# A change to a kernel

A Trainium2 kernel in raw Bass. Each change is traced through the code before it is run; then its result is given, and at the end why.

## The inputs

From the reference program:

~~~python
D_MODEL = 1024
BATCH = 1
SEQ = 512
DEPTH = 2
HEAD_DIM = 64
ATTN_HEADS = 8
ATTN_KV_HEADS = 2
ATTN_GROUP = ATTN_HEADS // ATTN_KV_HEADS
WINDOW = 128
ATTN_BLOCK = 128
ROPE_THETA = 10000.0
RET_HEADS = 4
RET_DK = 64
RET_DV = 64
RET_CHUNK = 128
GLA_HEADS = 4
GLA_DK = 32
GLA_DV = 64
GLA_CHUNK = 64
GLA_GATE_RANK = 16
GLA_GATE_NORMALIZER = 16.0
EPS = 1e-6
ATTN_W = ATTN_HEADS * HEAD_DIM
RET_W = RET_HEADS * RET_DV
GLA_W = GLA_HEADS * GLA_DV
D_MIX = ATTN_W + RET_W + GLA_W
IN_SIZES = (
    ATTN_HEADS * HEAD_DIM, ATTN_KV_HEADS * HEAD_DIM, ATTN_KV_HEADS * HEAD_DIM, ATTN_W,
    RET_HEADS * RET_DK, RET_HEADS * RET_DK, RET_HEADS * RET_DV, RET_W,
    GLA_HEADS * GLA_DK, GLA_HEADS * GLA_DK, GLA_HEADS * GLA_DV, GLA_W,
    GLA_GATE_RANK,
)
D_IN = sum(IN_SIZES)
IN_SPLITS = [int(s) for s in np.cumsum(IN_SIZES)[:-1]]
Q_BLOCK = 128
LN_EPS = 1e-5
RMS_EPS = 1e-5
N_BUCKETS = 32
MAX_DISTANCE = 2048
N_BIAS_COLS = 16
A_HEADS = 4
A_QK = 64
A_V = 128
D_V = 64
def setup_inputs(seed=0):
    out = dict(first_inputs(seed))
    for name, value in second_inputs(seed + 1).items():
        if name != "x":
            out[name + "_2"] = value
    return out
def setup_inputs(seed=0):
    import zlib
    import numpy as np
    out = dict(_drawn_inputs(seed))
    spreads = {}
    factors = {'pre_norm_gain': 3.238,
     'post_norm_gain': 5.763,
     'attn_sinks': 8.0,
     'gla_gate_b': 8.0,
     'gla_norm_gain': 7.901,
     'ev_lambda_2': 3.077,
     'ev_subln_2': 8.0,
     'od_cmp_pe_2': 7.821,
     'od_q_norm_2': 8.0,
     'od_kv_norm_2': 8.0,
     'ffn_conv_b_2': 8.0}
    for name, (base, spread) in spreads.items():
        noise = np.random.default_rng([zlib.crc32(name.encode()), seed]).standard_normal(out[name].shape)
        drawn = base * np.exp(spread * noise) if base else spread * noise
        out[name] = jnp.asarray(drawn.astype(out[name].dtype))
    for name, factor in factors.items():
        out[name] = (out[name] * factor).astype(out[name].dtype)
    return out
~~~

## The kernel

This version passes the check below. Parts that the changes do not touch are left out, as marked.

~~~python
from contextlib import ExitStack
import numpy as np
import concourse.bass as bass
from concourse import mybir
F32 = mybir.dt.float32
F32R = mybir.dt.float32r
I32 = mybir.dt.int32
ACT = mybir.ActivationFunctionType
ALU = mybir.AluOpType
AX = mybir.AxisListType
P = 128
T = 512
B = 128
# ... lines 14 to 82 left out
class Side:
    def __init__(self):
        self.given, self.taken, self.last = {}, {}, None
# ... lines 86 to 88 left out
    def signals(self, sem, n=1):
        self.given[id(sem)] = self.given.get(id(sem), 0) + n
        self.last = (sem, self.given[id(sem)])
        return sem
    def after(self, sem, n=1):
        self.taken[id(sem)] = self.taken.get(id(sem), 0) + n
        return self.taken[id(sem)]
# ... lines 96 to 102 left out
def build(nc, io, cst, out, stop=None):
    ctx = ExitStack()
    with ctx:
# ... lines 106 to 116 left out
        S = sb("S", [2, WIDEST])
# ... lines 118 to 130 left out
        for halves, at in ((WHI, 0), (WLO, 2 * TILE)):
# ... lines 132 to 134 left out
        MROPE = sb("MROPE", [2, T])
        MATS = sb("MATS", [8, P])
        SMALL = sb("SMALL", [1000])
# ... lines 138 to 151 left out
        TINY = sb("TINY", [160])
        RS_WIDE = sb("RS", [576])
        RS = RS_WIDE[:, 0:T]
        PS = ctx.enter_context(nc.psum_tensor("PS", [P, 8, T], F32))
        SCR = nc.dram_tensor("bias_vectors", [16, VEC_LEN], F32, kind="Internal").ap()
        IDN, STACK, ROT32, ONES_D, ONES_64, ONES_128, ONES_384, ONES_256 = (MATS[:, i, :] for i in range(8))
        EPS6, EPS5, ONE = TINY[:, 0:1], TINY[:, 1:2], TINY[:, 2:3]
        FREQ, LATE = TINY[:, 4:6], TINY[:, 6:7]
        UNIT_MAX = [TINY[:, c:c + 8] for c in (56, 152, 104)]
# ... lines 161 to 189 left out
        BFULL8 = BIAS[:, :].rearrange("p (h x) -> p h x", h=8)
        TABLE = SMALL[0:33, 0:16]
        GWB = [SMALL[:, 32 + 128 * l:160 + 128 * l] for l in range(LAYERS)]
        LAMP = SMALL[:, 600:856]
        CAUSAL = SMALL[:, 0:512]
        KCB = Z[:, 30, 0:124]
# ... lines 196 to 201 stand in the diff
        SQM2 = STAT[:, 2:5:2, :]
        MEAN_PS, MSQ_PS = PS[:, 4, :], PS[:, 5, :]
        RT = S[:, 1, 512:1024]
        NORM_SQ, NORM_RS = Z[:, 20:25, :], Z[:, 25:27, :]
        HALVES = [STAT[:, i, :] for i in range(4)]
        GPAD = S[:, 0, 0:1032].rearrange("p (a t) -> p a t", a=2)
# ... lines 208 to 239 left out
        SE += [RS_WIDE if at is None else spare(f"SEODD{i}", at, [SE_WIDTH[UNIT_BLOCKS[i % 4]]]) for i, at in enumerate(SE_AT)]
# ... lines 241 to 243 left out
        def sem(name):
            return ctx.enter_context(nc.semaphore(name))
        pe_step, act_step, dve_step = sem("pe_step"), sem("act_step"), sem("dve_step")
        pe_met, act_met, dve_met = sem("pe_met"), sem("act_met"), sem("dve_met")
        const_in, x_in, table_out, bias_in, stored = (sem(n) for n in ("const_in", "x_in", "table_out", "bias_in", "stored"))
        sum_ready, mean_ready, msq_ready, mean_sq, var_ready, row_ready, sq_taken = (
            sem(n) for n in ("sum_ready", "mean_ready", "msq_ready", "mean_sq", "var_ready", "row_ready", "sq_taken"))
        mod_dve = sem("mod_dve")
        first_in, rows_in, c_ready = sem("first_in"), sem("rows_in"), sem("c_ready")
        loaded = [sem(f"loaded{i}") for i in range(SLOTS)]
        mod_loaded = [sem(f"mod_loaded{k}") for k in range(KD)]
        mod_used, mod_rows, mod_columns, hot_in, pos_in, mats_in, mod_rows_dve, mod_added = (
            sem(n) for n in ("mod_used", "mod_rows", "mod_columns", "hot_in", "pos_in", "mats_in", "mod_rows_dve", "mod_added"))
        w_hi, w_split, w_used, hi_ready, lo_ready = (sem(n) for n in ("w_hi", "w_split", "w_used", "hi_ready", "lo_ready"))
        acc_ready, acc_free_act, acc_free_dve = sem("acc_ready"), sem("acc_free_act"), sem("acc_free_dve")
        at_scores, at_scaled, at_exp, at_probs, at_turned, at_turn_free, at_values, at_mixed = (
            sem(f"at_{n}") for n in ("scores", "scaled", "exp", "probs", "turned", "turn_free", "values", "mixed"))
        sq_ready, sq_used, rstd_ready, normed = sem("sq_ready"), sem("sq_used"), sem("rstd_ready"), sem("normed")
        sub_sums, sub_rstd, sub_spread = sem("sub_sums"), sem("sub_rstd"), sem("sub_spread")
        halves_used, gates_open, x_shifted = sem("halves_used"), sem("gates_open"), sem("x_shifted")
        gla_to_act, gla_to_pe, gla_act = sem("gla_to_act"), sem("gla_to_pe"), sem("gla_act")
        keys_to_exp, keys_exp, keys_ready = (sem(n) for n in ("keys_to_exp", "keys_exp", "keys_ready"))
        swa_scores, swa_scaled, swa_exp, swa_recip, swa_probs, swa_turned, swa_turn_free, swa_values, swa_mixed = (
            sem(f"swa_{n}") for n in ("scores", "scaled", "exp", "recip", "probs", "turned", "turn_free", "values", "mixed"))
        ret_scores, ret_masked, ret_values, ret_mixed = (sem(f"ret_{n}") for n in ("scores", "masked", "values", "mixed"))
        gla_far, gla_far_free, gla_own, gla_near, gla_weighed, gla_values, gla_mixed, gla_sums = (
            sem(f"gla_{n}") for n in ("far", "far_free", "own", "near", "weighed", "values", "mixed", "sums"))
        gla_summed, gla_kept = sem("gla_summed"), sem("gla_kept")
        gate_known = sem("gate_known")
        conv_ready, gelu_ready, cmp_ready = sem("conv_ready"), sem("gelu_ready"), sem("cmp_ready")
        zeros_ready = sem("zeros_ready")
        x_scaled, block_ready, block_var, block_rstd, last_in = (
            sem(n) for n in ("x_scaled", "block_ready", "block_var", "block_rstd", "last_in"))
        side_dve, side_act = sem("side_dve"), sem("side_act")
        def cols(w, c0, n, k0=0, nk=KD):
            return (0, n, nk, w[k0 * P:(k0 + nk) * P, c0:c0 + n].rearrange("(k p) n -> p k n", p=P))
        def at(part, d0):
            return (d0,) + part[1:]
        def job(kind, chunks, src, dst, how="copy", by="act", m=P, **more):
            return dict(kind=kind, chunks=chunks, src=src, dst=dst, how=how, by=by, m=m, **more)
        def feat(w, c0, src, dst, m=P, nk=KD, **more):
# ... lines 285 to 362 left out
        QA, KA, VA, BQ, BK, BV = 0, 4, 8, 12, 18, 24
# ... lines 364 to 375 left out
        CQT, SK, WK, SV, WV, CQ, CKV, KR, QN, QR, KN, MV, CK, CV = 0, 4, 6, 8, 9, 10, 13, 15, 16, 20, 22, 26, 30, 32
        def odd_jobs():
# ... lines 378 to 384 left out
            gates = quarters(w, 1280, 32, z(QN), raw, how="copy")
# ... lines 386 to 388 left out
            turned = dict(kind="R", chunks=[], of=stacked, rot=ROT32, cos=MROPE[:, 0, :], sin=MROPE[:, 1, :], by="dve")
# ... lines 390 to 440 left out
        def unit(groups, turns, values, dst, scale, joint=False, diff=False, gates=None, late=False):
            c, side, at = 0, any(g["side"] for g in groups), 0
            for g in groups:
                g["c"], c = c, c + g["n"]
            n_main = sum(not g["side"] for g in groups)
            softmaxes = []
            if joint:
                softmaxes = [(a, 0, c, a) for a in range(2)]
            else:
                for g in groups:
                    for a in range(2):
# ... lines 452 to 458 stand in the diff
            return [blocks[i:i + 4] for i in range(0, len(blocks), 4)]
        def back(view, x, n, stride=1):
            end = x - stride * n
            cut = slice(x, end if end >= 0 else None, -stride)
            return view[:, cut] if len(view.shape) == 2 else view[:, :, cut]
        def swa_pairs():
            got = []
            for t in range(4):
                for b in range(NB):
                    k0 = max(0, b - 1)
                    n = (b + 1 - k0) * B
                    got.append(dict(t=t, b=b, n=n, q=[half(AQ + t, h, b * B, B) for h in range(2)],
                                    k=[half(AK + (t // 2 + h) % 2, h, k0 * B, n) for h in range(2)], bias=WINDOW[:, 2 * B - n:2 * B],
                                    values=[ztok(AV, kb, 64 * (t // 2), 64) for kb in range(k0, b + 1)]))
# ... lines 473 to 477 left out
        def even_units():
            got = []
            for h0 in (0, 2):
                for b in UNIT_BLOCKS:
                    n = (b + 1) * B
                    bias = back(BFULL4[:, h0:h0 + 2, :], b * B + 127, n)
# ... lines 484 to 486 left out
                    values = [(a, ztok(VA + h0 + a, kb, 0, P)) for kb in range(b + 1) for a in range(2)]
                    got.append(unit(groups, turns, values, H[:, h0:h0 + 2, b * B:b * B + B], 64 ** -0.5, diff=True))
            for t in range(2):
                for b in UNIT_BLOCKS:
                    groups, turns, values, c = [], [], [], 0
# ... lines 492 to 504 left out
        def odd_units():
            got = []
            for t in range(4):
                g = t // 2
                for b in UNIT_BLOCKS:
# ... lines 510 to 514 left out
                    bias = back(BFULL8[:, 2 * t:2 * t + 2, :], B * b + 511, n)
                    groups += [group(q, [[Z[r, kt + (g + a) % 2, 0:n]] for a, r in enumerate(rows)], n, bias) for kt in (SK, WK)]
                    values = [(a, VC[:, g, :]) for a in range(2)]
# ... lines 518 to 523 left out
                    gates = [GATES[:, b * 24 + br * 8 + 2 * t:b * 24 + br * 8 + 2 * t + 2] for br in range(3)]
                    got.append(unit(groups, [[(a, 0, 31) for a in range(2)]] + fours(turns), values,
                                    H[:, t, b * B:b * B + B], 64 ** -0.5, gates=gates, late=b == 0))
            for t in range(4):
                for b in UNIT_BLOCKS:
# ... lines 529 to 532 left out
                    bias = back(CAUSAL, b * B + 127, n).unsqueeze(1).broadcast_to([P, 2, n])
                    turns = fours([(a, kb * B, B) for kb in range(b + 1) for a in range(2)])
                    values = [(a, ztok(MV + t, kb, 64 * a, 64)) for kb in range(b + 1) for a in range(2)]
                    got.append(unit([group(q, k, n, bias)], turns, values, H[:, 4 + t, b * B:b * B + B], 96 ** -0.5))
            return got
        LOWS_AT = {True: {17: (0, 1, 2, 3, 4)},
                   False: {22: (0,), 23: (1,), 24: (2,), 25: (3,), 28: (4,), 32: (5,), 33: (6,)}}
        HIGHS_AT = {True: {18: (0, 1), 19: (2, 3, 4)},
                    False: {21: (0,), 22: (1,), 23: (2,), 24: (3,), 26: (4,), 30: (5,), 34: (6,)}}
        UNITS = {"even_mix": even_units(), "odd_mix": odd_units()}
        OWNER, TURN_BANK = [], []
        def turns_collected(at):
            return max((n + 1 for n in range(at) if TURN_BANK[n] == TURN_BANK[at]), default=0)
        def count_units():
            n_unit = n_score = n_scaled = n_exp = n_prob = n_value = 0
            mains, sides, filled, read = [], [], {}, {4: 0, 7: 0}
            for u in UNITS["even_mix"] + UNITS["odd_mix"]:
                u["n"], n_unit = n_unit, n_unit + 1
                u["se"] = u["n"] % 4 if u["n"] < len(UNITS["even_mix"]) else 4 + u["n"] % 8
                u["before"] = filled.get(u["se"])
                filled[u["se"]] = u
                for g in u["groups"]:
                    seen = sides if g["side"] else mains
                    g["free"] = (seen[-1] if seen else 0) if g["side"] else (seen[-2] if len(seen) > 1 else 0)
                    g["bank"] = 4 if g["side"] else 2 * (len(mains) % 2)
                    n_score, n_scaled = n_score + 2, n_scaled + 2
# ... lines 559 to 565 stand in the diff
                    [g["count"] - 1 + a for g in u["groups"] for a in range(2)]
                u["turn"], u["ring"] = len(TURN_BANK), len(OWNER)
                u["place"] = u["ring"] + (4 if u["n"] < len(UNITS["even_mix"]) else 0)
# ... lines 569 to 578 stand in the diff
        stages = [("mod", 0)]
        for l in range(LAYERS):
            stages += [(s, l) for s in ("prenorm", "proj", "mix", "out")][0 if l else 1:]
        stages += [("even_in", 0), ("even_mix", 0), ("even_out", 0), ("up", 0), ("down", 0),
                   ("odd_in", 0), ("odd_up", 0), ("odd_mix", 0), ("odd_out", 0), ("up", 1), ("last", 1)]
        if stop:
# ... lines 585 to 619 left out
        def split_chunks():
            c, landed, n_jobs, n_used, got = 0, [0] * SLOTS, 0, 0, []
            turn, freed, held = 0, [None] * 6, 0
            for s, l in stages:
                n_jobs += BANKS.get(s, 0)
                first = len(got)
                for j in jobs_of(s, l):
                    for i, parts in enumerate(j["chunks"]):
                        landed[c % SLOTS] += 16 * len(parts)
                        if j["kind"] in "FT":
                            last = i == len(j["chunks"]) - 1
                            n_used += not last
                            done = (acc_ready, n_jobs + banks_of(j)) if last else (w_used, n_used)
# ... lines 633 to 652 left out
        def _(pool):
            n_const = [0]
            def load(dst, src):
                n_const[0] += 1
                pool.dma_start(dst, src).then_inc(const_in, 16)
# ... lines 658 to 724 left out
        def _(pe):
# ... lines 726 to 737 left out
            def done(ins):
# ... lines 739 to 751 left out
            def first_jobs_of(jobs, n, lag, at_step, also):
                banks, at = [begin(j["by"]) for j in jobs], at_split[0]
# ... lines 754 to 786 left out
            def row_features(j):
                banks, k, total = [], 0, 2 * len(j["chunks"])
# ... lines 789 to 809 left out
            def linear(jobs, n_inputs, meet=None, lag=LAG, at_step=None, also=None, head=2):
# ... lines 811 to 814 left out
                for j in jobs:
# ... lines 816 to 840 left out
                    elif j["kind"] == "F":
                        k, total = 0, sum(parts[0][2] for parts in j["chunks"])
# ... lines 843 to 888 left out
            def last_rows(n_met):
                def turned(b):
# ... lines 891 to 927 left out
            def head_sums(ones, n, squares, of):
                for i in range(n):
                    bank = begin("act")
                    pe.wait_ge(sq_ready, squares + i + 1)
                    done(mm(bank, ones, of[:, i, :], start=True, stop=True))
            def attention(units):
                def scores(u, g):
                    if g["free"]:
                        pe.wait_ge(at_scaled, g["free"])
                    if u["gates"] and g["side"]:
                        mm(PS[:, g["bank"], 0:2 * g["n"]], g["q"], g["k"], start=True, stop=True).then_inc(at_scores, 2)
                        return
                    last = len(g["q"][0]) - 1
                    for k in range(last + 1):
                        for a in range(2):
                            out = PS[:, g["bank"], a * g["n"]:(a + 1) * g["n"]] if g["side"] else PS[:, g["bank"] + a, 0:g["n"]]
                            if g["side"] and a:
                                pe.wait_ge(at_scores, g["ready"] - 1)
                            ins = mm(out, g["q"][a][k], g["k"][a][k], start=(k == 0), stop=(k == last))
# ... lines 947 to 953 stand in the diff
                        pe.wait_ge(at_turn_free, turns_collected(at))
                    buf = SE[u["se"]]
                    for x, (a, c, w) in enumerate(u["turns"][i]):
                        c += a * u["width"]
                        ins = nc.tensor.transpose(PS[0:w, TURN_BANK[at], x * B:x * B + B], buf[:, c:c + w], IDN)
                    ins.then_inc(at_turned, 1)
                def values(u):
                    pe.wait_ge(at_turn_free, u["turned"])
                    if u["mixed_before"]:
                        pe.wait_ge(at_mixed, u["mixed_before"])
                    blocks = [(ET_SLOTS[(u["place"] + i) % 10][0:w, x, :]) for i, four in enumerate(u["turns"])
                              for x, (a, c, w) in enumerate(four)]
                    last = len(blocks) - 2
                    for a in range(2) if u["diff"] else [None]:
                        for i, ((b, v), probs) in enumerate(zip(u["values"], blocks)):
# ... lines 969 to 975 stand in the diff
                    pe.wait_ge(at_scaled, units[-1]["groups"][-1]["count"])
                    for k in range(4):
                        pe.wait_ge(sq_ready, n_sq + k + 1)
                        ins = mm(PS[32 * k:32 * k + 32, 0, :], ONES_128[:, 0:32], SQ4[:, k, :], start=True, stop=True)
                    ins.then_inc(sub_sums, 1)
                def head_rstd():
                    pe.wait_ge(sub_rstd, 1)
                    for k in range(4):
                        r = slice(32 * k, 32 * k + 32)
                        ins = mm(PS[:, k, :], ONES_128[r, :], RSUB[r, :], start=True, stop=True)
                    ins.then_inc(sub_spread, 1)
                even = units is UNITS["even_mix"]
                n = len(units)
                for i in range(-1, n + 4):
                    turns = range(len(units[i - 3]["turns"])) if 0 <= i - 3 < n else []
                    groups = units[i + 1]["groups"] if i + 1 < n else []
                    for x in range(max(len(turns), len(groups))):
                        if x < len(turns):
                            turn(units[i - 3], x)
# ... lines 995 to 1002 left out
            def swa_lane(l):
                todo, n0 = swa_pairs(), 16 * l
                def scores(i):
# ... lines 1006 to 1020 left out
                def values(i):
# ... lines 1022 to 1043 left out
            def state_lane(l):
# ... lines 1045 to 1064 left out
                def ret_value(n):
# ... lines 1066 to 1071 left out
                    for a in range(2):
                        mm(PS[64 * a:64 * a + 64, 6, jb * B:T], ztok(RV + t, jb, 64 * a, 64), RET_E[jb % 2][:, a, 0:T - jb * B],
                            start=(jb == 0), stop=(jb == NB - 1), skip_group_check=True).then_inc(ret_values, 1)
# ... lines 1075 to 1310 left out
        def _(act):
# ... lines 1312 to 1350 left out
            def weights(upto):
                while n_hi[0] < min(upto, len(chunks)):
# ... lines 1353 to 1356 left out
                    fn(WHI[pair][:, 0:raw.shape[1], :], raw, ACT.Copy).then_inc(w_hi, 1)
# ... lines 1358 to 1363 left out
            def linear(jobs, l, tail=None, late=None, hold=False, early=False, three=False, to_three=False, loads=None):
                n, upto = 0, at_split[0] + sum(len(j["chunks"]) for j in jobs if j["kind"] in "FT") if hold else len(chunks)
                weights(at_split[0] + 1)
                for i, j in enumerate(jobs):
# ... lines 1368 to 1371 left out
                    if jobs[0]["how"] == "conv" and l == 1 and 2 + KD <= i < 2 + 2 * KD:
                        x = X[:, i - 2 - KD, :]
                        act.wait_ge(*me.last)
                        fn(x, x, ACT.Copy, scale=ALPHA).then_inc(me.signals(x_scaled), 1)
# ... lines 1376 to 1412 left out
                    if how == "copy" and "scale" in j:
                        fn(j["dst"], bank[0:m, :], ACT.Copy, scale=j["scale"]).then_inc(me.signals(acc_free_act), 1)
                    elif how == "copy":
                        fn(j["dst"], bank, ACT.Copy).then_inc(me.signals(acc_free_act), 1)
                    elif how == "halves":
# ... lines 1418 to 1424 left out
                        fn(j["dst"], bank, ACT.Copy).then_inc(me.signals(acc_free_act), 1)
                    elif how == "gates":
                        act.wait_ge(gates_open, j["l"] + 1)
                        for q in range(4):
                            r = slice(32 * q, 32 * q + m)
                            fn(j["dst"][r, :], bank[r, :], ACT.Copy).then_inc(me.signals(act_step if q < 3 else acc_free_act), 1)
                    elif how == "silu":
                        fn(j["dst"], bank, ACT.Silu).then_inc(me.signals(acc_free_act), 1)
# ... lines 1433 to 1438 left out
                    elif how == "rstd":
                        a = 0 if j["first"] == 0 else 1
                        fn(NORM_RS[:, a, :], bank, ACT.Ln, bias=EPS5).then_inc(me.signals(acc_free_act), 1)
                        if a:
                            act.wait_ge(*me.last)
                            fn(NORM_RS, NORM_RS, ACT.Exp, scale=-0.5).then_inc(me.signals(rstd_ready), 1)
                    elif how == "swap":
# ... lines 1446 to 1448 left out
                        fn(j["dst"], bank, ACT.Copy).then_inc(me.signals(acc_free_act), 1)
                    elif how == "sigmoid":
                        fn(j["to"], bank[:, 0:96], ACT.Sigmoid).then_inc(me.signals(acc_free_act), 1)
                    elif how == "turned":
                        fn(j["to"], bank[:, 0:j["to"].shape[1]], ACT.Copy).then_inc(me.signals(acc_free_act), 1)
# ... lines 1454 to 1456 left out
                    elif how == "kct":
                        fn(KCB, X[:, 0, 0:124], ACT.Copy, scale=0.0).then_inc(me.signals(act_step), 1)
# ... lines 1459 to 1471 left out
                if tail is not None and jobs[0]["how"] == "res":
# ... lines 1473 to 1477 left out
                elif tail is not None:
                    act.wait_ge(msq_ready, me.after(msq_ready))
                    rstd(RS, MSQ_PS, EPS6)
            def attention(units):
                def exp(u, i):
                    act.wait_ge(at_scaled, u["maxima"][i])
# ... lines 1484 to 1489 stand in the diff
                    four, at, ring = u["turns"][i], u["turn"] + i, u["ring"] + i
                    w = four[0][2]
                    act.wait_ge(at_turned, at + 1)
                    if ring >= 10:
                        act.wait_ge(at_values, OWNER[ring - 10]["done"])
                    fn(ET_SLOTS[(u["place"] + i) % 10][0:w, 0:len(four), :],
# ... lines 1496 to 1501 stand in the diff
                def squares():
                    act.wait_ge(*me.last)
                    for k in range(4):
                        fn(SQ4[:, k, :], H[:, k, :], ACT.Square).then_inc(me.signals(sq_ready), 1)
                def head_rstd():
                    act.wait_ge(sub_sums, 1)
                    fn(RSUB, PS[:, 0, :], ACT.Ln, bias=EPS5).then_inc(me.signals(act_step), 1)
                    act.wait_ge(*me.last)
# ... lines 1510 to 1515 stand in the diff
                    exps = range(len(units[i - 1]["softmaxes"])) if 0 <= i - 1 < n else []
                    turns = range(len(units[i - 3]["turns"])) if 0 <= i - 3 < n else []
                    for x in range(max(len(exps), len(turns))):
                        if x < len(exps):
                            exp(units[i - 1], x)
                        if x < len(turns):
                            collect(units[i - 3], x)
                        if x == 0 and 0 <= i - 5 < n:
                            mixed(units[i - 5])
                    if not exps and not turns and i >= 5:
                        mixed(units[i - 5])
                    if even and i == 13:
                        squares()
                    if even and i == 16:
                        head_rstd()
                    for k in HIGHS_AT[even].get(i, ()):
                        high(k)
                    for c in range(2):
                        if i - 5 >= max(place_left(units, chunks[at_split[0] + a][3]) for a in range(c + 1)):
                            weights(at_split[0] + c + 1)
            def swa_lane(l):
                todo, n0 = swa_pairs(), 16 * l
                def exps(i):
                    n = todo[i]["n"] + 1
                    for a in range(2):
                        at = 2 * (i % 3) + a
                        act.wait_ge(swa_scaled, 2 * (n0 + i) + a + 1)
                        fn(pair_e(i % 3, a, n), PAIR_S[:, i % 3, a, 0:n], ACT.Exp, bias=NMAX[:, at:at + 1], scale=-1.0,
                            accum_out=DEN[:, at:at + 1]).then_inc(me.signals(swa_exp), 1)
# ... lines 1545 to 1549 left out
                def mixed(i):
# ... lines 1551 to 1553 left out
                def normalise(i):
                    n, r = todo[i]["n"], i % 3
                    act.wait_ge(swa_recip, n0 + i + 1)
                    for a in range(2):
                        e = pair_e(r, a, n)
                        fn(e, e, ACT.Copy, scale=RDEN[:, 2 * r + a:2 * r + a + 1]).then_inc(me.signals(swa_probs), 1)
# ... lines 1560 to 1570 left out
            def state_lane(l):
                def log_decays():
                    me.emptied_by("dve")
                    act.wait_ge(gla_to_act, me.after(gla_to_act))
                    fn(z(TMP), z(TMP), ACT.Exp, scale=-1.0).then_inc(me.signals(act_step), 1)
                    act.wait_ge(*me.last)
                    fn(z(TMP), z(TMP), ACT.Ln, bias=ONE).then_inc(me.signals(gla_act), 1)
# ... lines 1578 to 1580 left out
                def decays():
                    act.wait_ge(gla_to_act, me.after(gla_to_act))
                    fn(z(Q1)[:, B:T], z(Q1)[:, B:T], ACT.Exp).then_inc(me.signals(act_step), 1)
                    fn(z(Q2), z(Q2), ACT.Exp).then_inc(me.signals(act_step), 1)
                    fn(GK1, GK1, ACT.Exp).then_inc(me.signals(gla_act), 1)
# ... lines 1586 to 1588 left out
                def within(qb):
                    for keys in GK2[qb % 2]:
                        act.wait_ge(keys_to_exp, me.after(keys_to_exp))
                        fn(keys, keys, ACT.Exp).then_inc(me.signals(keys_exp), 1)
                    act.wait_ge(gla_to_act, me.after(gla_to_act))
                    fn(GPROD[qb % 2], GPROD[qb % 2], ACT.Exp).then_inc(me.signals(gla_act), 1)
# ... lines 1595 to 1625 left out
                for qb in range(1, NB):
# ... lines 1627 to 1635 left out
                    if qb == 3:
                        act.wait_ge(*me.last)
                        fn(RET_RS, RET_RS, ACT.Ln, bias=EPS6).then_inc(me.signals(act_step), 1)
                    gla_mix(qb - 1)
                    far(qb)
                    if qb == 3:
                        act.wait_ge(*me.last)
                        fn(RET_RS, RET_RS, ACT.Exp, scale=-0.5).then_inc(me.signals(rstd_ready), 1)
# ... lines 1644 to 1679 left out
            def gla_rstd(l):
                act.wait_ge(gla_sums, 2 * (l + 1))
                fn(GLA_RS, PS[:, 6:8, :], ACT.Ln, bias=EPS6).then_inc(me.signals(act_step), 1)
# ... lines 1683 to 1791 left out
        def _(dve):
            me = Side()
            tt, ts, stt = nc.vector.tensor_tensor, nc.vector.tensor_scalar, nc.vector.scalar_tensor_tensor
# ... lines 1795 to 1847 left out
            def added(k, n):
                tiles, root = slice(k, k + n), RS.unsqueeze(1).broadcast_to([P, n, T])
# ... lines 1850 to 1859 left out
            def low(k, t, bias, hi=HI):
# ... lines 1861 to 1863 left out
                else:
                    stt(LO[:, k, :], t, bias, HI[:, k, :], ALU.add, ALU.subtract).then_inc(me.signals(lo_ready), 1)
# ... lines 1866 to 1877 left out
            def last_rows():
                def bank(b, h):
                    return PS[:, 2 * b + h, :]
                def stored_rows(b):
# ... lines 1882 to 1888 left out
                    for h in range(2):
                        stt(rows[h], rows[h], LAST_RSTD[:, b:b + 1], shift[h], ALU.mult, ALU.add).then_inc(row_ready, 1)
# ... lines 1891 to 1907 left out
            def linear(jobs, l, tail=None, hold=False, three=False, to_three=False):
                n, upto = 0, at_split[0] + sum(len(j["chunks"]) for j in jobs if j["kind"] in "FT") if hold else len(chunks)
                weights(at_split[0] + 1)
                for i, j in enumerate(jobs):
# ... lines 1912 to 1925 left out
                    if j["by"] != "dve":
# ... lines 1927 to 1929 left out
                        if j["how"] == "conv":
# ... lines 1931 to 1936 left out
                            stt(c, g[:, 1:T + 1], tap[1], c, ALU.mult, ALU.add).then_inc(me.signals(dve_step), 1)
                            dve.wait_ge(*me.last)
                            stt(c, g[:, 0:T], tap[0], c, ALU.mult, ALU.add).then_inc(me.signals(conv_ready), 1)
# ... lines 1940 to 1951 left out
                    elif j["how"] == "res":
                        bank = take()
                        dve.wait_ge(*me.last)
                        stt(j["dst"], j["dst"], ALPHA, bank, ALU.mult, ALU.add).then_inc(me.signals(acc_free_dve), 1)
# ... lines 1956 to 1958 left out
                        elif 1 < j["n"] < KD - 1:
                            dve.wait_ge(*me.last)
                            tt(XSUM, XSUM, j["dst"], ALU.add).then_inc(me.signals(dve_step), 1)
            def attention(units):
                def scaled(u):
                    if u["before"]:
                        dve.wait_ge(at_turned, u["before"]["turned"])
                    buf, nmax = SE[u["se"]][:, 0:2 * u["width"]].rearrange("p (a t) -> p a t", a=2), UNIT_MAX[u["n"] % 3]
                    if u["n"] >= 3:
                        dve.wait_ge(at_exp, every[u["n"] - 3]["exps"])
                    for n, g in enumerate(u["groups"]):
                        dve.wait_ge(at_scores, g["ready"])
                        for a in range(2):
                            at = u["softmaxes"][a if u["joint"] else 2 * n + a][3]
                            score = PS[:, g["bank"], a * g["n"]:(a + 1) * g["n"]] if g["side"] else PS[:, g["bank"] + a, 0:g["n"]]
                            first = HUGE
                            if u["joint"] and n:
                                dve.wait_ge(at_scaled, g["count"] - 3 + a)
                                first = nmax[:, at:at + 1]
                            nc.vector.tensor_tensor_reduce(buf[:, a, g["c"]:g["c"] + g["n"]], score, g["bias"][:, a, :], -u["scale"],
                                                           first, ALU.add, ALU.min, nmax[:, at:at + 1]).then_inc(at_scaled, 1)
                def normalise(u):
                    buf, den, rden = SE[u["se"]], UNIT_DEN[u["n"] % 3], UNIT_RDEN[u["n"] % 2]
                    dve.wait_ge(at_exp, u["exps"])
                    k = len(u["softmaxes"])
                    nc.vector.reciprocal(rden[:, 0:k], den[:, 0:k]).then_inc(me.signals(dve_step), 1)
                    dve.wait_ge(*me.last)
                    if u["gates"]:
                        tt(rden[:, 0:2], rden[:, 0:2], u["gates"][0], ALU.mult).then_inc(me.signals(dve_step), 1)
# ... lines 1988 to 1991 left out
                    if u["late"]:
                        ts(rden[:, 0:2], rden[:, 0:2], LATE, None, ALU.mult).then_inc(me.signals(dve_step), 1)
                        dve.wait_ge(*me.last)
                    if u["diff"]:
                        w = u["width"] // 2
                        for a in range(2):
                            e = buf[:, a * u["width"] + w:a * u["width"] + 2 * w]
                            ts(e, e, rden[:, 2 * a + 1:2 * a + 2], LAM, ALU.mult, ALU.mult).then_inc(me.signals(at_probs), 1)
                        dve.wait_ge(*me.last)
                        for a in range(2):
                            e0, e1 = (buf[:, a * u["width"] + m * w:a * u["width"] + m * w + w] for m in range(2))
                            stt(e0, e0, rden[:, 2 * a:2 * a + 1], e1, ALU.mult, ALU.add).then_inc(me.signals(at_probs), 1)
                        return
                    for a, c, w, at in u["softmaxes"]:
                        c += a * u["width"]
                        ts(buf[:, c:c + w], buf[:, c:c + w], rden[:, at:at + 1], None, ALU.mult).then_inc(me.signals(at_probs), 1)
                def head_scaled():
                    dve.wait_ge(sub_spread, 1)
# ... lines 2010 to 2021 stand in the diff
                        weights(at_split[0] + 1)
                    for k in LOWS_AT[even].get(i, ()):
                        low(k, H[:, k, :], None, HI_MIXED)
                        if even and k == 1:
                            weights(at_split[0] + 1)
            def swa_lane(l):
                todo, n0 = swa_pairs(), 16 * l
                def scaled(i):
# ... lines 2030 to 2033 left out
                    for a in range(2):
                        dve.wait_ge(swa_scores, 2 * (n0 + i) + a + 1)
                        nc.vector.tensor_tensor_reduce(PAIR_S[:, r, a, 0:n], PS[:, a, 0:n], u["bias"], -64 ** -0.5,
                                                       SINKS[:, h0 + a:h0 + a + 1], ALU.add, ALU.min,
                                                       NMAX[:, 2 * r + a:2 * r + a + 1]).then_inc(swa_scaled, 1)
                def recips(i):
                    r = i % 3
                    dve.wait_ge(swa_exp, 2 * (n0 + i + 1))
                    nc.vector.reciprocal(RDEN[:, 2 * r:2 * r + 2], DEN[:, 2 * r:2 * r + 2]).then_inc(me.signals(swa_recip), 1)
# ... lines 2043 to 2049 left out
            def state_lane(l):
                def gate_logits():
# ... lines 2052 to 2054 left out
                    stt(z(TMP), z(LA), -1.0, z(LA), ALU.mult, ALU.max).then_inc(me.signals(gla_to_act), 1)
# ... lines 2056 to 2123 left out
                def products_within(qb):
# ... lines 2125 to 2127 left out
                    stt(GPROD[qb % 2], GPROD[qb % 2], 1.0, heads(kk, SUB), ALU.min, ALU.mult).then_inc(me.signals(dve_step), 1)
# ... lines 2129 to 2423 left out
~~~

## The check

Each version is built for the chip and then run in the instruction-level simulator with its race detector on. The run must end, and the outputs must be finite and agree with the reference within bounds. A version can fail by a data race, a semaphore race, a deadlock, NaN or inf, wrong values, a read of memory that it has not written, or a refusal by the build. The simulator fills memory that was never written with NaN and refuses most reads of bytes that still belong to an earlier tile.

## Change 1, to the kernel above

~~~diff
--- before.py
+++ after.py
@@ -196,6 +196,7 @@
         VC = SMALL[0:31, 576:704].rearrange("p (g d) -> p g d", g=2)
         H1 = SMALL[:, 704:828].rearrange("p (h c) -> p h c", h=2)
         GATES = SMALL[:, 860:956]
+        TOTALS = SMALL[:, 704:832]
         SQ4, RSUB = Z[:, 8:12, :], Z[:, 30, :]
         STAT = S.rearrange("p a t -> p (a t)").rearrange("p (a t) -> p a t", a=5)
         SQS, XSUM, SQSUM, MEAN2 = STAT[:, 0:2, :], STAT[:, 2, :], STAT[:, 3, :], STAT[:, 4, :]
@@ -452,7 +453,7 @@
                         softmaxes.append((a, g["c"], g["n"], a if g["side"] else 2 * side + n_main * a + at))
                     at += not g["side"]
             return dict(groups=groups, turns=turns, values=values, dst=dst, scale=scale, joint=joint, diff=diff, gates=gates,
-                        late=late, width=c, side=side, n_main=n_main, softmaxes=softmaxes)
+                        deferred=not diff and gates is None, late=late, width=c, side=side, n_main=n_main, softmaxes=softmaxes)
         def group(q, k, n, bias, side=False):
             return dict(q=q, k=k, n=n, bias=bias, side=side)
         def fours(blocks):
@@ -559,7 +560,7 @@
                     g["ready"], g["count"] = n_score, n_scaled
                     seen.append(n_scaled)
                 n_exp += len(u["softmaxes"])
-                n_prob += len(u["softmaxes"]) if not u["diff"] else 4
+                n_prob += 4 if u["diff"] else 0 if u["deferred"] else len(u["softmaxes"])
                 n_value += 2
                 u["exps"], u["probs"], u["done"] = n_exp, n_prob, n_value
                 u["maxima"] = [n_scaled - 1 + a for a in range(2)] if u["joint"] else \
@@ -569,10 +570,14 @@
                 OWNER.extend([u] * len(u["turns"]))
                 TURN_BANK.extend(5 + (u["turn"] + i) % 2 for i in range(len(u["turns"])))
                 latent = u["n"] >= len(UNITS["even_mix"]) + 16
+                m = u["n"] - (len(UNITS["even_mix"]) if u["n"] >= len(UNITS["even_mix"]) else 0)
+                u["tiles"] = (2 * (m // 4), 2 * (m // 4) + 1) if u["diff"] else (4 + m // 4 - 2,) if u["joint"] else (m // 4,)
                 u["values_bank"] = 4 if latent and u["n"] % 2 else 7
                 u["mixed_before"], read[u["values_bank"]] = read[u["values_bank"]], u["n"] + 1
                 u["turned"] = len(TURN_BANK)
         count_units()
+        def tile_done(units, k):
+            return max(u["n"] for u in units if k in u["tiles"]) + 1
         def place_left(units, pair):
             places = {4 * pair + i for i in range(4)}
             return max(n for n, u in enumerate(units) if any((u["place"] + i) % 10 in places for i in range(len(u["turns"]))))
@@ -947,7 +952,9 @@
                             if k == last:
                                 ins.then_inc(at_scores, 1)
                 def turn(u, i):
-                    if i == 0:
+                    if i == 0 and u["deferred"]:
+                        pe.wait_ge(at_exp, u["exps"])
+                    elif i == 0:
                         pe.wait_ge(at_probs, u["probs"])
                     at = u["turn"] + i
                     if turns_collected(at):
@@ -969,7 +976,11 @@
                             if a is not None and b != a:
                                 continue
                             out = PS[:, 7, b * B:b * B + B] if u["diff"] else PS[64 * b:64 * b + 64, u["values_bank"], 0:B]
-                            ins = mm(out, v, probs, start=(i < 2), stop=(i >= last))
+                            ins = mm(out, v, probs, start=(i < 2), stop=(i >= last and not u["deferred"]),
+                                     skip_group_check=u["deferred"])
+                            if u["deferred"]:
+                                total = PS[64 * b:64 * b + 64, u["values_bank"], B:2 * B]
+                                ins = mm(total, ONES_128[0:v.shape[0], 0:64], probs, start=False, stop=(i >= last), skip_group_check=True)
                             if i >= last:
                                 ins.then_inc(at_values, 1)
                 def head_sums():
@@ -1484,6 +1495,9 @@
                     a, c, w, at = u["softmaxes"][i]
                     c += a * u["width"]
                     x = SE[u["se"]][:, c:c + w]
+                    if u["deferred"]:
+                        fn(x, x, ACT.Exp, bias=UNIT_MAX[u["n"] % 3][:, at:at + 1], scale=-1.0).then_inc(at_exp, 1)
+                        return
                     fn(x, x, ACT.Exp, bias=UNIT_MAX[u["n"] % 3][:, at:at + 1], scale=-1.0,
                         accum_out=UNIT_DEN[u["n"] % 3][:, at:at + 1]).then_inc(at_exp, 1)
                 def collect(u, i):
@@ -1496,6 +1510,8 @@
                         PS[0:w, TURN_BANK[at], 0:len(four) * B].rearrange("p (x q) -> p x q", x=len(four)), ACT.Copy) \
                         .then_inc(at_turn_free, 1)
                 def mixed(u):
+                    if u["deferred"]:
+                        return
                     act.wait_ge(at_values, u["done"])
                     out = PS[:, 7, 0:2 * B].rearrange("p (a q) -> p a q", a=2) if u["diff"] else PS[:, u["values_bank"], 0:B]
                     fn(u["dst"], out, ACT.Copy).then_inc(me.signals(at_mixed), 1)
@@ -1510,6 +1526,7 @@
                     fn(RSUB, RSUB, ACT.Exp, scale=-0.5).then_inc(me.signals(sub_rstd), 1)
                 def high(k):
                     act.wait_ge(*me.last)
+                    act.wait_ge(at_mixed, tile_done(units, k))
                     inputs([H[:, k, :]], even and k < 4, k, HI_MIXED)
                 n, even = len(units), units is UNITS["even_mix"]
                 for i in range(n + 5):
@@ -2010,12 +2027,20 @@
                     dve.wait_ge(*me.last)
                     for k in range(4):
                         stt(H[:, k, :], H[:, k, :], SUBG, PS[:, k, :], ALU.mult, ALU.mult).then_inc(me.signals(normed), 1)
+                def divided(u):
+                    dve.wait_ge(at_values, u["done"])
+                    bank = PS[:, u["values_bank"], :]
+                    nc.vector.reciprocal(TOTALS, bank[:, B:2 * B]).then_inc(me.signals(dve_step), 1)
+                    dve.wait_ge(*me.last)
+                    stt(u["dst"], bank[:, 0:B], 1 / 128, TOTALS, ALU.mult, ALU.mult).then_inc(me.signals(at_mixed), 1)
                 n, every, even = len(units), UNITS["even_mix"] + UNITS["odd_mix"], units is UNITS["even_mix"]
-                for i in range(n + 2):
+                for i in range(n + 5):
                     if i < n:
                         scaled(units[i])
-                    if i >= 2:
+                    if 0 <= i - 2 < n and not units[i - 2]["deferred"]:
                         normalise(units[i - 2])
+                    if 0 <= i - 5 < n and units[i - 5]["deferred"]:
+                        divided(units[i - 5])
                     if even and i == 17:
                         head_scaled()
                     if i == n + 1 and not even:
~~~

### Trace

1. The diff in order.
 - `TOTALS = SMALL[:, 704:832]` is one [128, 128] buffer. It lies over `H1` (704:828) and part of `LAMP` (600:856).
 - `unit` gains `deferred`, true for units that are neither diff nor gated.
 - `n_prob` no longer counts deferred units.
 - `count_units` adds `tiles`, and `tile_done` is new.
 - PE `turn` waits on `at_exp` for deferred units.
 - PE `values` adds ones-matmuls into columns B:2B of the values bank (7 or 4).
 - ACT `exp` drops `accum_out` for deferred units.
 - ACT `mixed` returns at once for them, without its `at_values` wait or its `at_mixed` increment.
 - ACT `high` waits on `at_mixed`.
 - DVE gains `divided` and its loop runs to n+5. `at_mixed` now has two incrementing engines.

2. Is the arithmetic right? ONES_128 reads as 1/128 by its name; its fill is left out. The sum is then total/128, its reciprocal is 128/total, and the factor `1 / 128` restores out/total. Operands: `reciprocal` reads PSUM and writes SBUF. The `stt` has one PSUM tensor and one SBUF tensor, within the limit of one PSUM tensor input. Both are legal.

3. Does `start=False` on the totals read stale bits? At i=0, b=0, the output matmul with start=True writes partitions 0-63 and clears the whole bank over quadrants 0 and 1. The total at columns 128:256 then finds clear bits and overwrites. At i=1, b=1, the same happens for quadrants 2 and 3. Later i has start=False for both matmuls and accumulates. The output stays in columns 0:128, disjoint from the total. `ins` is the later matmul, and matmuls complete in order, so `at_values` covers both.

4. Do the probability waits still count? Diff units add 4, gated units their softmaxes, deferred units 0, and `normalise` is skipped for the last kind. `turn` waits for `u["exps"]`, which ACT still increments. This agrees.

5. Can ACT and DVE increments of `at_mixed` be confused? Even units 0-7 are diff and 8-15 are taken as deferred. Unit 8 uses bank 7 with `mixed_before` = 8, so `values(8)` starts after ACT's eighth increment and `divided(8)` follows it. Unit 16 needs 16 and unit 32 needs 32, which orders the other handovers. Waits with absolute counts are sound.

6. What of waits through `Side`? `signals` counts only its own side's increments. After `divided(8)`, DVE holds `me.last` = (at_mixed, 1) while the semaphore is already 8, so `dve.wait_ge(*me.last)` passes at once. After the last even unit it holds (at_mixed, 8) while 16 is meant. ACT's mixed of unit 16 records 9 where 17 is meant. `high` is rescued by `tile_done`. The end-of-stage handoff, which must publish tile 5 of H, is left out. If it uses `me.last`, DVE's final write is not covered. This is a real weakness whose consumer is not printed.

7. Does DVE deadlock at even i=17? Previously the loop ended there. Now `low(0..4)` at i=17 precedes `divided(13)` at i=18. Assuming `low` waits for its high half, `low(4)` needs ACT's `high(4)` at i=19. That needs at_mixed ≥ 12, given by `divided(11)` at DVE i=16. ACT must also finish `collect(15)` at i=18, which needs PE's turns of unit 15 at PE iteration 18. `values(14)`, in the same iteration, needs `divided(13)`. If `values` stands after the turn loop, no cycle forms. If it stands inside, a later turn of unit 15 would be stuck. Lines 995 to 1002 are left out. The last PE trip, i = n+3, has neither turns nor groups and must still issue `values(15)`, which points to a call outside the x loop. No deadlock is shown.

8. Does ACT still know that ET slots are free before `weights`? The guard `i - 5 >= place_left` used to follow `mixed(units[i - 5])`, which waited for `at_values`. For deferred units that wait is gone. With unit p = i-5, ACT at i has collected unit p+2, whose turn follows `values(p)` on PE if `values` is issued each trip after the turns. This covers p up to n-3. For p = n-2 and n-1 no collect remains. At even i=19 and 20 nothing tells ACT that `values(14)` or `values(15)` has read its slots. By step 7, `values(14)` is even held until DVE leaves its lows. Whether the first two chunks' pairs are last used by those units depends on omitted turn lists and chunk order. This is a possible data race, not a proven one.

9. Is TOTALS safe between units? It is single, whereas `UNIT_RDEN` is rotated by two and `normalise` waits on its own `dve_step`. In the even mix every deferred unit uses bank 7, so `values(n+1)` waits for the earlier `stt` through `at_mixed`, and the next reciprocal follows it.

10. The odd latent units alternate banks. Unit 32 uses bank 7 and unit 33 bank 4, with `read[4]` = 0, so `values(33)` has no `at_mixed` wait. At DVE i=21 `divided` issues `stt(..., TOTALS, ...)` for unit 32. At i=22 `scaled(units[22])` runs, then `divided` of unit 33 waits only on `at_values` and issues `reciprocal(TOTALS, ...)`. Does any wait between imply that unit 32's `stt` ended? The `at_scores` wait concerns bank recycling through `at_scaled` increments issued before that `stt`. `at_values` of 33 depends on PE, which did not wait for unit 32's `at_mixed`. None closes it.

11. A middle pair, units 38 and 39: `values(39)` waits for at_mixed ≥ 38, which is unit 37 and not 38. The last pair, 46 and 47, waits for 46, which is unit 45. There `divided(47)` follows `divided(46)` with no scaling between. So the reciprocal's write to TOTALS is ordered against the previous read only by queue position. Issue order is not completion order, and the kernel uses semaphores between dependent DVE instructions. For a write after a read on VectorE the Trainium skill does not give a guarantee.

12. Remaining: who else uses SMALL 704:832? The LAMP readers and the H1 conv and gelu lines are left out. By name they belong before the mixes. No finding.

13. Weighing: the arithmetic, the PSUM flags and the absolute counts hold. The faults are all missing orders. The single TOTALS buffer across alternating banks is unordered on every schedule. ACT's lost `at_values` wait before `weights` and the side-local counts for a shared semaphore point the same way. A deadlock in the even tail is the second candidate. The forecast is a data race.

Verdict before the run: it fails with a data race (chance of passing: 24 in 100).

### Result

The version failed with a data race.

~~~text
RaceCondition: Single-core race (core 0)
READ(ETW0_102) without proper synchronization with prior op WRITE(WHI0_64) which is Activation instruction #778, but this READ is only synchronized with Activation instructions through #777.
Prior Instruction I-12531 : ACT Activation wait:S[acc_ready]>=127 out=[dt.float32r@WHI0_64_set:[[1024, 128], [1, 768]]] in=[dt.float32@RING_53_set+1024:[[8192, 128], [1, 768]], 0, 1, 0] func=ActivationFunctionType.Copy  update:S[w_hi]++1
Current Instruction I-5271 :  PE Matmult wait:S[at_mixed]>=15 out=[dt.float32@PS_set+3584:[[4096, 64], [1, 128]]] in=[dt.float32@ETW0_102_set:[[512, 128], [1, 128]], dt.float32@Z_51_set+12928:[[17408, 128], [1, 64]]] start_tensor_calc=True stop_tensor_calc=False tile_size=(128, 64) tile_position=(0, 0) 
~~~

## Trying a fix

Step 8 found this. `at_mixed` >= 15 marks `values(15)` on PE, whose probabilities in ETW0_102 were already overwritten by WHI0_64, ACT's #778 with `w_hi`. Deferred `mixed` must wait on `at_values` again. DVE's tail work blocks `divided`, so it must follow; steps 6 and 11 are mended too.

~~~diff
--- before.py
+++ after.py
@@ -537,5 +537,5 @@
                     got.append(unit([group(q, k, n, bias)], turns, values, H[:, 4 + t, b * B:b * B + B], 96 ** -0.5))
             return got
-        LOWS_AT = {True: {17: (0, 1, 2, 3, 4)},
+        LOWS_AT = {True: {20: (0, 1, 2, 3, 4)},
                    False: {22: (0,), 23: (1,), 24: (2,), 25: (3,), 28: (4,), 32: (5,), 33: (6,)}}
         HIGHS_AT = {True: {18: (0, 1), 19: (2, 3, 4)},
@@ -1511,9 +1511,10 @@
                         .then_inc(at_turn_free, 1)
                 def mixed(u):
+                    act.wait_ge(at_values, u["done"])
                     if u["deferred"]:
                         return
-                    act.wait_ge(at_values, u["done"])
                     out = PS[:, 7, 0:2 * B].rearrange("p (a q) -> p a q", a=2) if u["diff"] else PS[:, u["values_bank"], 0:B]
                     fn(u["dst"], out, ACT.Copy).then_inc(me.signals(at_mixed), 1)
+                    me.last = (at_mixed, u["n"] + 1)
                 def squares():
                     act.wait_ge(*me.last)
@@ -1551,4 +1552,5 @@
                         if i - 5 >= max(place_left(units, chunks[at_split[0] + a][3]) for a in range(c + 1)):
                             weights(at_split[0] + c + 1)
+                act.wait_ge(at_mixed, units[-1]["n"] + 1)
             def swa_lane(l):
                 todo, n0 = swa_pairs(), 16 * l
@@ -2030,8 +2032,10 @@
                 def divided(u):
                     dve.wait_ge(at_values, u["done"])
+                    dve.wait_ge(at_mixed, u["n"])
                     bank = PS[:, u["values_bank"], :]
                     nc.vector.reciprocal(TOTALS, bank[:, B:2 * B]).then_inc(me.signals(dve_step), 1)
                     dve.wait_ge(*me.last)
                     stt(u["dst"], bank[:, 0:B], 1 / 128, TOTALS, ALU.mult, ALU.mult).then_inc(me.signals(at_mixed), 1)
+                    me.last = (at_mixed, u["n"] + 1)
                 n, every, even = len(units), UNITS["even_mix"] + UNITS["odd_mix"], units is UNITS["even_mix"]
                 for i in range(n + 5):
@@ -2044,5 +2048,5 @@
                     if even and i == 17:
                         head_scaled()
-                    if i == n + 1 and not even:
+                    if i == n + 4 and not even:
                         weights(at_split[0] + 1)
                     for k in LOWS_AT[even].get(i, ()):
~~~

`weights` on ACT now follows `at_values` of every unit it overwrites. The even lows and odd weight split move to the last DVE trip, behind the last `divided`, so ACT's wait cannot close a cycle with them. ACT also waits for the final tile, and TOTALS is handed over by `at_mixed`. The main risk is a left-out handoff: a PE call between the last values, or a bank reused by the following stage. Chance of passing: 66 in 100.

The patched version passed the check.

The run confirms the patch as a whole: it cures the fault, and the change stays. The patched version was not run on a chip. ACT again waits for every deferred unit, more than `weights` needs; a wait just before `weights` would also order the overwrite. The even lows and odd weight split give up overlap with the last divisions. That they would block rests on left-out bodies of `low` and `weights`. The `TOTALS` and `me.last` hunks were not tested alone.

## Why change 1 failed

The rule comes from the code and the message: a buffer may be overwritten only in an order after its last reader, here by a wait on that reader or on a later matmul. Before the change, `mixed` made that wait on ACT for the unit at `i - 5`, so the index test on `place_left` was enough. The architecture page of the Trainium skill says engines run in parallel and meet only through semaphores, so a chip could be harmed too: the matmul could read weight bytes as probabilities (not run).

The trace in hindsight. The real cause is step 8's; step 13 ranked TOTALS above it.

Step 8's doubt, "not a proven one", is settled for unit 15.

Step 13's "unordered on every schedule" for TOTALS is unproven: the run stopped on the ET slot, and no message names TOTALS. The patched version adds `dve.wait_ge(at_mixed, u["n"])` before the reciprocal. Step 6's side-local counts (8 for 16, 9 for 17) recount correctly. The patched version sets `me.last` to the absolute count and has ACT wait for the last unit at the end of the stage.

Steps 2, 5, 6, 7, 8 and 12 rested partly on left-out lines.

To carry over. When work that waited for a consumer moves from one engine to another, list what the old engine did next on the strength of that wait, such as reusing aliased buffers behind an index-only guard. Check the last trips, where no later wait covers it.
